# A change to a kernel

A Trainium2 kernel in raw Bass. Each change is traced through the code before it is run; then its result is given, and at the end why.

## The inputs

From the reference program:

~~~python
D_MODEL = 1024
BATCH = 1
SEQ = 512
DEPTH = 2
CONV_GROUPS = 8
CONV_GROUP_DIM = 64
CONV_DIM = CONV_GROUPS * CONV_GROUP_DIM
CONV_WIDTH = 3
GLA_HEADS = 4
GLA_DK = 64
GLA_DV = 128
GLA_RANK = 16
GLA_TAU = 16.0
GLA_CHUNK = 64
SWA_HEADS = 8
SWA_KV_HEADS = 2
SWA_HEAD_DIM = 64
SWA_WINDOW = 128
SWA_BLOCK = 128
ROPE_THETA = 500000.0
ROPE_DIM = SWA_HEAD_DIM // 4
N_BRANCHES = 3
BRANCH_WIDTH = 512
D_FF = 4 * D_MODEL
NORM_EPS = 1e-6
SPLITS = (CONV_DIM, CONV_DIM, CONV_DIM,
          GLA_HEADS * GLA_DK, GLA_HEADS * GLA_DK, GLA_HEADS * GLA_DV, GLA_HEADS * GLA_DV, GLA_RANK,
          SWA_HEADS * SWA_HEAD_DIM, SWA_KV_HEADS * SWA_HEAD_DIM, SWA_KV_HEADS * SWA_HEAD_DIM,
          N_BRANCHES * D_MODEL)
N_IN = sum(SPLITS)
kernel_name = "hybrid_conv_gla_swa_parallel_gated"
_drawn_inputs = setup_inputs
def setup_inputs(seed: int = 0) -> dict:
    key = jax.random.key(seed)
    ks = jax.random.split(key, 20)
    f32 = jnp.float32
    nrm = lambda k, shape, scale: jax.random.normal(k, shape, f32) * scale
    x = jax.random.normal(ks[0], (BATCH, SEQ, D_MODEL), f32)
    positions = jnp.broadcast_to(jnp.arange(SEQ, dtype=jnp.int32)[None, :], (BATCH, SEQ))
    return {
        "x": x,
        "positions": positions,
        "norm1_w": 1.0 + nrm(ks[1], (DEPTH, D_MODEL), 0.02),
        "w_in": nrm(ks[2], (DEPTH, D_MODEL, N_IN), D_MODEL ** -0.5),
        "conv_w": nrm(ks[3], (DEPTH, CONV_WIDTH, CONV_DIM), CONV_WIDTH ** -0.5),
        "conv_b": nrm(ks[4], (DEPTH, CONV_DIM), 0.02),
        "gla_wa2": nrm(ks[5], (DEPTH, GLA_RANK, GLA_HEADS * GLA_DK), GLA_RANK ** -0.5),
        "gla_ba": nrm(ks[6], (DEPTH, GLA_HEADS * GLA_DK), 0.1),
        "gla_onorm_w": 1.0 + nrm(ks[7], (DEPTH, GLA_DV), 0.02),
        "q_norm_w": 1.0 + nrm(ks[8], (DEPTH, SWA_HEAD_DIM), 0.02),
        "k_norm_w": 1.0 + nrm(ks[9], (DEPTH, SWA_HEAD_DIM), 0.02),
        "sinks": nrm(ks[10], (DEPTH, SWA_HEADS), 0.5),
        "w_branch": nrm(ks[11], (DEPTH, N_BRANCHES, BRANCH_WIDTH, D_MODEL), BRANCH_WIDTH ** -0.5),
        "w_o": nrm(ks[12], (DEPTH, D_MODEL, D_MODEL), D_MODEL ** -0.5),
        "norm2_w": 1.0 + nrm(ks[13], (DEPTH, D_MODEL), 0.02),
        "w_up": nrm(ks[14], (DEPTH, D_MODEL, D_FF), D_MODEL ** -0.5),
        "w_down": nrm(ks[15], (DEPTH, D_FF, D_MODEL), D_FF ** -0.5),
    }
def setup_inputs(seed=0):
    import zlib
    import numpy as np
    out = dict(_drawn_inputs(seed))
    spreads = {}
    factors = {'conv_b': 4.375,
     'gla_ba': 2.973,
     'gla_onorm_w': 6.801,
     'q_norm_w': 8.0,
     'k_norm_w': 8.0,
     'sinks': 56.848}
    for name, (base, spread) in spreads.items():
        noise = np.random.default_rng([zlib.crc32(name.encode()), seed]).standard_normal(out[name].shape)
        drawn = base * np.exp(spread * noise) if base else spread * noise
        out[name] = __import__('jax').numpy.asarray(drawn.astype(out[name].dtype))
    for name, factor in factors.items():
        out[name] = (out[name] * factor).astype(out[name].dtype)
    return out
~~~

## The kernel

This version passes the check below. Parts that the changes do not touch are left out, as marked.

~~~python
import concourse.bass as bass
from concourse import mybir
from contextlib import ExitStack
import numpy as np
D_MODEL, SEQ, DEPTH = 1024, 512, 2
P = 128
KT = D_MODEL // P
TT = SEQ // P
CONV_DIM, GLA_HEADS, GLA_DK, GLA_DV, GLA_RANK, GLA_CHUNK = 512, 4, 64, 128, 16, 64
SWA_HEADS, SWA_KV, SWA_DIM = 8, 2, 64
N_BRANCH, BRANCH_W, D_FF = 3, 512, 4096
BK = BRANCH_W // P
# ... lines 13 to 54 left out
PE_ORDER = """gq0.0 gq1.0 UT0 UT1 gk0.0 UT2 UT3 gk1.0 gq0.1 gq1.1 NROW gk0.1 gk1.1 kva0 kva1 kva2 kva3 sq0.012 AT sq0.3 sq1.0 ZA
sq1.123 sq2 sq3 gv0 gv1.01 KT0 gv1.23 gv2 gv3.012 KT1 ATT0 gv3.3 KD QT0 gr0.0 ATT1 QT1 gr0.1 QT2 gr0.2 SC0 QT3 gr0.3
gr1.01 SC1 KV0 gr1.23 PT0 gr2.01 KV1 PV0 gr2.23 gr3.0 PT1 SC2 gr3.12 SC3 gr3.3 GO0 cx0.0 GO1 PV1 cx0.1 cx1.0 PT2 cx1.1
# ... lines 58 to 73 stand in the diff
up22 up23 dn28 dn29 dn30 dn31 dn32 dn33 dn34 dn35 dn36 dn37 dn38 dn39 dn40 dn41 up24 up25 up26 up27 up28 up29 up30
up31 dn42 dn43 dn44 dn45 dn46 dn47 dn48 dn49 dn50 dn51 dn52 dn53 UT4 UT5 UT6 UT7 dn54 dn55""".split()
ACT_LATE = """+wo3 +wo4 +wo5 wc0 +wo6 wc1 wc2 +wo7 wc3 +wo8 wc4 wh1 +wo9 wh2 wc5 +wo10 wh3 +wo11 +wo12 +wo13 +up0 V0 V1 V2 V3 +up1
sq0 V4 +up2 +up3 sq2 sq1 V5 V6 sq3 V7 rl0 hh0 +up4 rl1 rl2 rl3 +up5 hh1 +up6 +up7 hh2 hh3 rl4 dh0 rl5 +dn0 hh4 +dn1
# ... lines 78 to 98 left out
for _u in PROJ + GATES + [u for u in MLP if u.startswith("up")]:
    _kind, _i = step_of(_u)
# ... lines 101 to 107 left out
ACC_BANKS = {}
for _u in LAYER:
    _kind, _i = step_of(_u)
    if _kind in TOKEN_KINDS:
# ... lines 112 to 122 left out
    elif _kind in ("gq", "gk"):
# ... lines 124 to 136 left out
FILL = {}
def add_fills(layer, words):
    for word in words:
        FILL[layer, word] = len(FILL)
for _l in range(DEPTH):
    for _word in PE_ORDER:
        _name = pieces_of(_word)[0]
        _kind, _i = step_of(_name)
        if _name in UNIT or (_kind == "UT" and _l == 0):
# ... lines 146 to 153 stand in the diff
    if _l < DEPTH - 1:
        add_fills(_l + 1, [f"UT{k}" for k in range(KT // 2, KT)])
X_TILES = [(0, 1), (2, 1), (1, 1), (3, 1), (0, 0), (1, 0), (2, 0), (3, 0)]
X_RIGHT = TT
PC = dict(cw=0, cb=12, ba=16, on=18, qn=19, kn=19 + SWA_DIM, sink=19 + 2 * SWA_DIM)
# ... lines 159 to 165 stand in the diff
PI_1, PI_2 = 6.28125, 0.001934051513671875
PI_3 = TWO_PI - PI_1 - PI_2
ROUND = 1.5 * 2.0 ** 23
def hybrid_trunk(nc, x, x_cols, positions, params, w_in, gla_wa2, w_branch, w_o, w_up, w_down, norms, consts, gmask, out):
    f32, f32r, i32 = mybir.dt.float32, mybir.dt.float32r, mybir.dt.int32
    ALU, ACT, AX = mybir.AluOpType, mybir.ActivationFunctionType, mybir.AxisListType
    ctx = ExitStack()
    with ctx:
        TILE = 2048
        BASE = -(-nc.sbuf_base // 64) * 64
        def at(name, tile, shape, dt=f32, extra=0):
            return nc.alloc_sbuf_tensor_at(name, [P] + shape, dt, offset=BASE + tile * TILE + extra)
# ... lines 178 to 205 left out
              (at("mixed_s1_lo", 72, [BK, SEQ], f32r)[:, :, 2 * P:], at("mixed_s1_hi", 56, [BK, SEQ], f32r)[:, :, 2 * P:])]
        m11, m12, m21, m22 = (mixed[:, BK * half:BK * half + BK, 2 * P * row:2 * P * row + 2 * P] for row in range(2) for half in range(2))
        mixed_diff = at("mixed_diff", 92, [BK, 2 * P])[:]
# ... lines 209 to 215 stand in the diff
        vd = at("swa_v", 90, [TT, SWA_KV, SWA_DIM])
        pT = at("probs_keys", 91, [2, 4, P])
        th = [at(f"gla_gate_tanh{i}", (93, 98)[i], [SEQ]) for i in range(2)]
# ... lines 219 to 239 left out
        def after(name, shape, dt=f32):
            nonlocal o
            t = nc.alloc_sbuf_tensor_at(name, [P] + shape, dt, offset=BASE + o)
# ... lines 243 to 249 stand in the diff
        raw_ga = after("raw_ga", [KT, GLA_RANK])
        small = after("small", [64])
        nw = after("norm_weights", [2 * DEPTH * KT])
        stat = after("stat", [3, TT * HEADS_Q])
        stat_i = after("stat_bits", [TT * HEADS_Q], i32)
# ... lines 255 to 265 left out
        sso = after("squares_o_sums", [TT, GLA_HEADS])
        fo = after("factors_o", [TT, GLA_HEADS])
        xss = after("squares_x_sums", [TT])
        rsq2 = after("rsqrt_tokens_mlp_sq", [TT])
        rsq2_minus = after("rsqrt_tokens_mlp_sq_minus", [TT])
# ... lines 271 to 277 stand in the diff
        bank = [ctx.enter_context(nc.psum_tensor(f"bank{i}", [P, SEQ], f32)) for i in range(4)]
        def sem(name):
            return ctx.enter_context(nc.semaphore(name))
        in_full, masks_full, pos_full, gm_full, nw_full, par_full, out_full = map(
            sem, "in_full masks_full pos_full gm_full nw_full par_full out_full".split())
        x_full = [sem(f"x_full{i}") for i in range(TT)]
        x_right = [sem(f"x_right{i}") for i in range(TT)]
        xc_full = [sem(f"x_columns_full{i}") for i in range(KT)]
        raw_full = [sem(f"raw_full{i}") for i in range(2)]
        raw_free = [sem(f"raw_free{i}") for i in range(2)]
        down_full = [sem(f"down_full{i}") for i in range(PAIRS)]
        down_free = [sem(f"down_free{i}") for i in range(PAIRS)]
        sum_3_full = [sem(f"sum_3_full{i}") for i in range(PAIRS)]
        sum_1_full = [sem(f"sum_1_full{i}") for i in range(PAIRS)]
        again_full = [sem(f"again_full{i}") for i in range(PAIRS)]
        sum_2_full = [sem(f"sum_2_full{i}") for i in range(PAIRS)]
        sum_4_full = [sem(f"sum_4_full{i}") for i in range(PAIRS)]
        acc_free = [sem(f"acc_free{i}") for i in range(4)]
        bank_free = [sem(f"bank_free{i}") for i in range(4)]
        (par_free, hi_done, lo_done, unit_done, tile_done, bank_full, ready0, rs_ready, a_ready, ga_ready,
# ... lines 298 to 313 stand in the diff
        def ahead(l, u):
            n = unit_at(l, u) + AHEAD
            return (n // UNITS, LAYER[n % UNITS]) if n < DEPTH * UNITS else None
# ... lines 317 to 357 left out
        def tile_ready(engine, l, key, t):
            banks = ACC_BANKS[key]
            if t < len(banks) - 1:
                engine.wait_ge(tile_done, l * TILES + TILE_OF[key] + t + 1)
            elif len(banks) == TT:
                engine.wait_ge(unit_done, unit_at(l, key + "3") + 1 + UNIT_CREDIT)
            else:
                kind = {"w": "wo", "p": "dn"}[key[0]]
                engine.wait_ge(unit_done, unit_at(l, f"{kind}{2 * int(key[1:]) + 1}") + 1 + UNIT_CREDIT)
# ... lines 367 to 371 left out
        def _(sp):
            sp.dma_start(cst[:, 0:CC["scan"]], consts[:, 0:CC["scan"]]).then_inc(in_full, 16)
# ... lines 374 to 392 left out
            sp.dma_start(raw[0][:, KT // 2:, :], rows(w_in, 0, KT // 2 * P, KT // 2, COL["gq"], SLAB_COLS)).then_inc(first_full, 16)
# ... lines 394 to 398 left out
            for l in range(DEPTH):
# ... lines 400 to 421 left out
                for g in range(N_BRANCH):
                    for half in range(2):
                        if g == 1:
                            blocks_in(0, half, w_o[l])
                        first = 8 * g + 4 * half
# ... lines 427 to 451 left out
        def _(pe):
            pe.sem_inc(unit_done, UNIT_CREDIT)
            pe.wait_ge(ready0, 1)
            def open_bank(l, name):
                f = FILL[l, name]
                pe.wait_ge(bank_free[f % 4], f // 4 + 1)
                return bank[f % 4]
# ... lines 459 to 485 left out
            def token_unit(l, u, left_h, left_l, tiles=range(TT), ready=None, ready_at=None):
# ... lines 487 to 493 left out
                for t in tiles:
# ... lines 495 to 497 left out
                    for row in range(2):
                        k = 2 * part + row
                        to = acc[t][:, 0:cols]
# ... lines 501 to 507 left out
            def product(l, u, tiles):
                kind, number = step_of(u)
                pair, i = number % 2, use_of(l, u)[1]
                key = f"{'w' if kind == 'wo' else 'p'}{number // 2}"
                n = l * QUARTERS + number // 14
                h, lo = wh_rows[unit_at(l, u) % SPLIT], wl_rows[unit_at(l, u) % SPLIT]
                if tiles[0] == 0:
# ... lines 515 to 519 left out
                    else:
                        ready, first = ((hid_ready, 8 * n), (hid_ready, 8 * n + 4), (sums_ready, 4 * n), (sums_ready, 4 * n),
                                        (diff_ready, 4 * n), (sums_ready, 4 * n), (hid_ready, 8 * n + 4))[i]
                        pe.wait_ge(ready, first + 2 * pair + 2)
                for t in tiles:
                    if pair == 0:
                        open_acc(l, key, t)
                    to = acc[ACC_BANKS[key][t]]
# ... lines 528 to 563 left out
            for l in range(DEPTH):
                for step in PE_ORDER if l else PE_FIRST + PE_ORDER[PE_ORDER.index("kva0"):]:
# ... lines 566 to 586 left out
                    elif kind == "ZA":
                        for pair in range(2):
                            b = open_bank(l, word + "ab"[pair])
                            pe.wait_ge(ga_ready, l + 1)
                            nc.tensor.matmul(b[:], wa2[:, pair * P:(pair + 1) * P], gaT[0:GLA_RANK, :],
                                             start=True, stop=True).then_inc(bank_full, 1)
                    elif kind in ("KD", "QT"):
# ... lines 594 to 599 left out
                        last.then_inc(bank_full, 1)
                    elif kind == "KT":
# ... lines 602 to 605 left out
                        last.then_inc(bank_full, 1)
                    elif kind == "ATT":
                        both = [open_bank(l, word + half) for half in "ab"]
                        pe.wait_ge(gla_qk, l * 2 + i + 1)
                        for t in range(TT):
                            for odd, c in ((0, 0), (1, 1), (0, 1), (1, 0)):
# ... lines 612 to 615 left out
                                if t == TT - 1 and odd != c:
                                    last.then_inc(bank_full, 1)
                    elif kind == "KV":
# ... lines 619 to 621 left out
                        for t in (3, 0, 1, 2):
                            for odd, h in ((0, 0), (1, 1), (0, 1), (1, 0)):
# ... lines 624 to 630 left out
                                if t == 2 and odd != h:
                                    last.then_inc(bank_full, 1)
                    elif kind == "GO":
# ... lines 634 to 643 left out
                        for c in range(4 * i, 4 * i + 4):
                            to = slice(GLA_CHUNK * (c % 2), GLA_CHUNK * (c % 2 + 1))
                            for pair in range(2 if c else 0):
                                at_o = slice((c // 2 % 2 * 2 + pair) * P, (c // 2 % 2 * 2 + pair + 1) * P)
                                for odd in range(2):
# ... lines 649 to 653 left out
                                    if c % 4 == 3 and pair == 1:
                                        last.then_inc(bank_full, 1)
                    elif kind == "YT":
# ... lines 657 to 660 left out
                        last.then_inc(bank_full, 1)
                    elif kind == "SC":
# ... lines 663 to 665 left out
                        first = 0 if n else P
                        for j in range(2):
                            for odd in range(2):
                                r = SWA_DIM * odd
                                last = nc.tensor.matmul(
                                    both[odd][:, j * 2 * P + first:(j + 1) * 2 * P],
                                    sq[r:r + SWA_DIM, 2 * half + j, n * P:(n + 1) * P],
                                    kd[r:r + SWA_DIM, (n - 1) * P + first:(n + 1) * P], start=True, stop=True)
                                if j == 1:
# ... lines 675 to 685 stand in the diff
                        def weighted(kv, cur):
                            r = SWA_DIM * kv
# ... lines 688 to 698 stand in the diff
                def gates(g, first):
                    for half in range(2):
                        for kind, i in gate_steps(g, half):
                            if kind == "gate":
                                if i >= first:
# ... lines 704 to 714 left out
                for step in PE_LATE:
                    word, pieces = pieces_of(step)
                    kind, i = step_of(word)
                    if kind == "V":
                        if i < KT // 2:
                            pe.wait_ge(x_left_added, 32 * (l + 1))
# ... lines 721 to 725 left out
                    elif l < DEPTH - 1:
                        transposed_x(l + 1, word, x_upd, 16 * l + 8 + X_RIGHT)
        @block.scalar
        def _(act):
            act.dma_start(nw[:], norms).then_inc(nw_full, 16)
# ... lines 731 to 737 stand in the diff
                return bank[f % 4], bank_free[f % 4]
            def split_high(l, u):
                if step_of(u)[0] in BLOCK_KINDS:
# ... lines 741 to 752 left out
                nc.scalar.activation(split_view(True, u, l), raw_view(u), ACT.Copy).then_inc(hi_done, 1)
# ... lines 754 to 756 left out
            def norm_high(l, name, second):
# ... lines 758 to 764 left out
                nc.scalar.activation(uh[:, k, :], b[:], ACT.Copy, scale=nw[:, col:col + 1]).then_inc(u_hi, 1)
# ... lines 766 to 769 left out
            def sum_high(l, i):
                act.wait_ge(ws_val, l * 4 + (4 if i else 1))
                nc.scalar.activation(ws[i][1], ws_sum[i], ACT.Copy, scale=0.5).then_inc(ws_hi, 1)
            act.wait_ge(ready0, 1)
            nc.scalar.activation(junk[:, 0:1], zero_col, ACT.Sin)
            act.wait_ge(angle_ready, 1)
            nc.scalar.activation(sin8[:], angle[:, 0], ACT.Sin)
            nc.scalar.activation(angle[:, 2], angle[:, 0], ACT.Sin, scale=0.5).then_inc(sines_ready, 1)
            def first_high(u, k):
                return nc.scalar.activation(split_view(True, u)[:, k], raw_view(u)[:, k], ACT.Copy)
            act.wait_ge(first_full, 16)
            first_high("gq0", slice(KT // 2, KT)).then_inc(first_hi, 1)
# ... lines 782 to 784 left out
            first_high("gq1", slice(KT // 2, KT)).then_inc(first_hi, 1)
            for k in range(KT // 2):
                if k == KT // 2 - 1:
                    act.wait_ge(raw_full[0], 16)
                    first_high("gq0", slice(0, KT // 2)).then_inc(hi_done, 1)
                norm_high(0, f"UT{k}", 0)
            first_high("gq1", slice(0, KT // 2)).then_inc(hi_done, 1)
            split_high(0, "gk0")
            for l in range(DEPTH):
                for word in ACT_ORDER:
# ... lines 795 to 800 left out
                    elif kind == "ss":
                        if l:
                            act.wait_ge(x_upd, 16 * (l - 1) + 8 + max(X_TILES.index((i, half)) for half in range(2)) + 1)
# ... lines 804 to 823 left out
                    elif kind == "gv":
                        a, free = tile_ready(act, l, "gv", i)
                        nc.scalar.activation(vt[:, i, :], a[:], ACT.Copy, scale=rst[:, i:i + 1]).then_inc(free, 1)
# ... lines 827 to 832 left out
                    elif kind == "gate":
                        act.wait_ge(gate_scaled, l * 24 + i + 1)
                        nc.scalar.activation(gt[:, i, :], gt[:, i, :], ACT.Tanh, scale=0.5).then_inc(gate_ready, 1)
                    elif kind == "cb":
                        act.wait_ge(conv_val, l * 4 + i + 1)
                        nc.scalar.activation(yh[:, i, :], conv[i % 2][:], ACT.Copy).then_inc(conv_hi, 1)
# ... lines 839 to 851 left out
                    elif kind == "ZB":
# ... lines 853 to 856 left out
                        nc.scalar.activation(gb[:], b_end[:], ACT.Exp, scale=-1.0 / 16).then_inc(gla_exps, 1)
                    elif kind == "KT":
                        b, free = filled(l, word)
                        nc.scalar.activation(kendT[:, i].rearrange("p t n -> p (t n)"), b[:], ACT.Copy).then_inc(free, 1)
                        nc.scalar.drain().then_inc(kendT_ready, 1)
                    elif kind in ("KD", "QT"):
                        b, free = filled(l, word)
                        nc.scalar.activation(kd[:] if kind == "KD" else sq[:, i, :], b[:], ACT.Copy).then_inc(free, 1)
                        nc.scalar.drain().then_inc(qT_ready, 1)
                    elif kind == "GO":
                        if i:
                            act.wait_ge(yo_summed, l * 4 + 2)
                        for odd in range(2):
                            b, free = filled(l, word + "ab"[odd])
                            o4 = b[:].rearrange("p (t k n) -> p t k n", t=2, k=2)
                            nc.scalar.activation(yo[i][:, :, odd::2, :], o4, ACT.Copy)
                            nc.scalar.activation(sqo[odd][:], o4, ACT.Square).then_inc(free, 1)
                            nc.scalar.drain().then_inc(yo_sq, 1)
                    elif kind == "YT":
                        b, _ = filled(l, word)
# ... lines 877 to 900 stand in the diff
                        for odd in range(2):
                            r = slice(SWA_DIM * odd, SWA_DIM * (odd + 1))
                            last = nc.scalar.activation(
                                yh[r, 8 + 2 * half:10 + 2 * half, n * P:(n + 1) * P],
                                b[r, 2 * odd * P:(2 * odd + 2) * P].rearrange("p (j c) -> p j c", j=2), ACT.Copy)
                        last.then_inc(pv_hi, 1)
                for g in range(N_BRANCH):
                    for half in range(2):
                        for kind, i in gate_steps(g, half):
                            if kind == "gate" and i >= 4:
                                split_ahead(l, f"gate{i}")
                                act.wait_ge(gate_scaled, l * 24 + i + 1)
                                nc.scalar.activation(gt[:, i % 4, :], gt[:, i % 4, :], ACT.Tanh, scale=0.5).then_inc(gate_ready, 1)
                            elif kind == "br":
# ... lines 915 to 918 left out
                                if g == N_BRANCH - 1:
                                    act.wait_ge(mixed_done, l * 8 + i % 8 + 1)
                                    nc.scalar.activation(yh[:, i % 8, :], mixed[:, i % 8, :], ACT.Copy, scale=0.5).then_inc(mx_hi, 1)
                for word in ACT_LATE:
# ... lines 923 to 935 left out
                    elif kind == "sq":
                        act.wait_ge(x_upd, 16 * l + (6, 8, 6, 8)[i])
                        if i < 2:
                            act.wait_ge(x_left_added, 32 * (l + 1))
# ... lines 940 to 942 left out
                    elif kind == "wc":
# ... lines 944 to 946 left out
                        nc.scalar.activation(g, a[:], ACT.Copy).then_inc(free, 1)
                        nc.scalar.drain().then_inc(wg_ready, 1)
# ... lines 949 to 953 left out
                    elif kind == "hh":
                        if k < BK:
                            nc.scalar.activation(h11[0][:, k, :], hid[:, k, 0:2 * P], ACT.Copy).then_inc(hid_hi, 1)
                        else:
                            nc.scalar.activation(h2[0][:, k - BK, :], hid[:, k, :], ACT.Copy).then_inc(hid_hi, 1)
                    elif kind == "dh":
                        act.wait_ge(diff_val, l * QUARTERS + i + 1)
                        nc.scalar.activation(hd[0][:], hd_sum[:], ACT.Copy).then_inc(diff_hi, 1)
                    elif kind == "sh":
                        act.wait_ge(sums_val, l * QUARTERS * BK + i + 1)
                        nc.scalar.activation(hs[0][:, i % BK], hs_sum[:, i % BK], ACT.Copy).then_inc(sums_hi, 1)
        @block.gpsimd
        def _(pool):
            for l in range(DEPTH):
                for use in range(USES):
# ... lines 969 to 978 left out
                    for pair in range(PAIRS):
                        b11, b12, b21, b22 = blocks(pair)
                        pool.wait_ge(down_full[pair], (n + 1) * 32)
                        pool.dma_start(b12, b22, accum_op=ALU.add).then_inc(sum_3_full[pair], 16)
# ... lines 983 to 1020 left out
        def _(dve):
# ... lines 1022 to 1028 left out
            def filled(l, name):
                f = FILL[l, name]
                dve.wait_ge(bank_full, f + 1)
                return bank[f % 4], bank_free[f % 4]
# ... lines 1033 to 1121 left out
            for l in range(DEPTH):
                for word in DVE_ORDER:
# ... lines 1124 to 1207 left out
                    elif kind == "ZA":
                        for pair in range(2):
                            b, free = filled(l, word + "ab"[pair])
                            V.tensor_scalar(gb[:, pair, :], b[:], par[:, PC["ba"] + pair:PC["ba"] + pair + 1], None,
                                            ALU.add).then_inc(free, 1)
# ... lines 1213 to 1252 left out
                        V.tensor_tensor(kin[:, i, :], gk[:, i, :], kin[:, i, :], ALU.mult)
                        V.drain()
                        V.tensor_tensor(gk[:, i, :], gk[:, i, :], gb[:, i, :], ALU.mult).then_inc(gla_qk, 1)
# ... lines 1256 to 1262 stand in the diff
                        be, free_e = filled(l, word + "a")
                        bo, free_o = filled(l, word + "b")
                        V.tensor_copy(S[:, i, 0, :], be[:, 0:P])
# ... lines 1266 to 1274 left out
                    elif kind == "GO":
                        for odd in range(2):
                            dve.wait_ge(yo_sq, l * 4 + 2 * i + odd + 1)
                            V.tensor_reduce(sso[:, 2 * i:2 * i + 2, odd::2], sqo[odd][:], AX.X, ALU.add).then_inc(yo_summed, 1)
# ... lines 1279 to 1292 left out
                    elif kind == "YT":
                        b, free = filled(l, word)
                        dve.wait_ge(gla_hi, l * 4 + i + 1)
                        V.scalar_tensor_tensor(out=yl[:, 4 + i, :], in0=b[:], scalar=par[:, PC["on"]:PC["on"] + 1],
# ... lines 1297 to 1312 stand in the diff
                        V.drain()
                        V.tensor_scalar(neg4[buf], m4, -1.0, None, ALU.mult)
                        V.tensor_tensor(d4[buf], sink, m4, ALU.subtract)
                        V.drain().then_inc(scores_ready, 1)
                    elif kind == "SM":
                        dve.wait_ge(exps_ready, l * 8 + i + 1)
                        V.tensor_tensor(den4[i % 2], sum4[i % 2], es4[i % 2], ALU.add)
# ... lines 1320 to 1325 stand in the diff
                        dve.wait_ge(pv_hi, l * 8 + i + 1)
                        for odd in range(2):
                            r = slice(SWA_DIM * odd, SWA_DIM * (odd + 1))
                            at_y = (r, slice(8 + 2 * half, 10 + 2 * half), slice(n * P, (n + 1) * P))
                            last = V.tensor_tensor(yl[at_y], b[r, 2 * odd * P:(2 * odd + 2) * P].rearrange("p (j c) -> p j c", j=2),
# ... lines 1331 to 1336 left out
                def mixed_low(d):
                    dve.wait_ge(mx_hi, l * 8 + d + 1)
                    V.scalar_tensor_tensor(out=yl[:, d, :], in0=mixed[:, d, :], scalar=0.5, in1=yh[:, d, :].bitcast(f32),
                                           op0=ALU.mult, op1=ALU.subtract).then_inc(mx_ready, 1)
                def sum_low(i):
                    dve.wait_ge(ws_hi, l * 4 + i + 1)
                    V.scalar_tensor_tensor(out=ws[i][0], in0=ws_sum[i], scalar=0.5, in1=ws[i][1].bitcast(f32),
                                           op0=ALU.mult, op1=ALU.subtract).then_inc(ws_ready, 1)
                for g in range(N_BRANCH):
                    final = g == N_BRANCH - 1
                    for half in range(2):
                        first = 8 * g + 4 * half
                        for kind, i in gate_steps(g, half):
# ... lines 1350 to 1360 left out
                            dve.wait_ge(gate_ready, l * 24 + i + 1)
                            a, free = done(dve, l, f"br{i}")
                            V.scalar_tensor_tensor(out=T[i % 2], in0=gt[:, i % 4, :], scalar=1.0, in1=a[:],
                                                   op0=ALU.add, op1=ALU.mult).then_inc(free, 1)
                            V.drain()
                            V.tensor_tensor(mixed[:, i % 8, :], mixed[:, i % 8, :], T[i % 2], ALU.add)
                            if final:
                                V.drain().then_inc(mixed_done, 1)
                                if i % 8 == BK - 1:
                                    V.tensor_tensor(mixed_diff, m21, m11, ALU.subtract).then_inc(ws_val, 1)
# ... lines 1371 to 1377 left out
                def down_sums(q, place, t):
                    i, last = PRODUCT[place], q == QUARTERS - 1
                    a, free = tile_ready(dve, l, f"p{PRODUCTS * q + place}", t)
                    if i in (1, 5, 6):
                        row, half = {1: (0, 0), 5: (0, 1), 6: (1, 0)}[i]
                        scaled_into_x(row, t, half, a[:]).then_inc(free, 1)
                        if last and i != 5:
                            V.drain().then_inc(x_upd, 1)
                        return
                    if last and i == 3:
                        scaled_into_x(0, t, 1, a[:])
                        scaled_into_x(1, t, 1, a[:]).then_inc(free, 1)
                        V.drain().then_inc(x_upd, 2)
# ... lines 1391 to 1394 left out
                    else:
                        V.tensor_tensor(g, g, a[:], ALU.add).then_inc(free, 1)
# ... lines 1397 to 1428 left out
                def branch_fold(i):
                    g1, g6, _, g7 = (g[:] for g in gsum)
                    if i == 1:
                        dve.wait_ge(wg_ready, l * 6 + 4)
                        V.tensor_tensor(g7, g7, g6, ALU.add).then_inc(g_full, 1)
# ... lines 1434 to 1436 left out
                for word in DVE_LATE:
# ... lines 1438 to 1447 left out
                    elif kind == "ws":
# ... lines 1449 to 1453 left out
                        V.drain().then_inc(ws_val, 3)
# ... lines 1455 to 1485 left out
                    elif kind == "dl":
                        dve.wait_ge(diff_hi, l * QUARTERS + i + 1)
                        V.tensor_tensor(hd[1][:], hd_sum[:], hd[0][:].bitcast(f32), ALU.subtract).then_inc(diff_ready, 4)
# ... lines 1489 to 1506 left out
def constants():
    c = np.zeros((P, N_CONST), np.float32)
    p = np.arange(P)
    c[p, CC["ident"] + p] = 1.0
# ... lines 1511 to 1522 stand in the diff
    a = {k: np.asarray(v) for k, v in inputs.items()}
    def cols(w):
# ... lines 1525 to 1533 left out
        np.broadcast_to(sinks, (DEPTH, P, SWA_HEADS))], axis=2)
    norms = np.concatenate([a["norm1_w"], a["norm2_w"]]).reshape(2 * DEPTH * KT, P).T
    consts, gmask = constants()
# ... lines 1537 to 1549 left out
~~~

## The check

Each version is built for the chip and then run in the instruction-level simulator with its race detector on. The run must end, and the outputs must be finite and agree with the reference within bounds. A version can fail by a data race, a semaphore race, a deadlock, NaN or inf, wrong values, a read of memory that it has not written, or a refusal by the build. The simulator fills memory that was never written with NaN and refuses most reads of bytes that still belong to an earlier tile. The race detector takes semaphore waits and drains, with what follows from them, as order. Queue order serves between TensorE's matmuls and transposes, except in the row-tile case below; on another engine it does not order a compute instruction's write after an earlier compute instruction's read, whatever the distance. It also counts as data races, when nothing orders them, two engines on one PSUM bank and 32-partition quadrant, reads included; two matmuls from different row tiles of one tiling mode into one bank and quadrant; and two Pool instructions in which different Q7 cores both read or both write the same 16 partitions, the cores being counted from each operand's start partition. A wait on an engine's compute instruction covers its earlier compute instructions. Most reads of SBUF or PSUM bytes last written under another tensor's name are refused, padding included.

## Change 1, to the kernel above

~~~diff
--- before.py
+++ after.py
@@ -58,16 +58,16 @@
 cx2.0 PV2 cx2.1 cx3 cc0.0 PT3 SC4 cc0.1 PV3 SC5 YT0 cc1 cc2 cc3.0 YT1 PT4 cc3.1 SC6 YT2 PV4 cb0 PT5 YT3 cb1.0 SC7 PV5
 cb1.1 cb2 PT6 cb3 PV6 gate0.0 PT7 gate0.1 gate1.0 PV7 gate1.1 gate2 gate3""".split()
 PE_FIRST = "gq0.0 gq1.0 gq0.1 gq1.1 gk0 gk1.0 UT0 NROW gk1.1".split()
-ACT_ORDER = """+gk1 UT0 UT1 ss0 UT2 UT3 ss1 ss2 ss3 +kva0 +kva1 attz +kva2 +kva3 +sq0 +sq1 +sq2 kva0 kva1 kva2 kva3 +sq3 +gv0 ZA +gv1
-+gv2 sq0 sq1 sq2 sq3 ZB +gv3 KT0 +gr0 +gr1 +gr2 gv0 gv1 KT1 gv2 KD +gr3 gv3 QT0 QT1 QT2 QT3 +cx0 SC0 SM0 SC1 +cx1 PT0
-SM1 PV0 +cx2 gr0 PT1 gr1 gr2 SC2 gr3 +cx3 GO0 SC3 SM2 GO1 +cc0 SM3 PV1 PT2 mz1 +cc1 mz2 mz0 mz3 PV2 +cc2 +cc3 PT3 SC4
-+cb0 YT0 PV3 SM4 +cb1 SC5 +cb2 SM5 YT1 PT4 +cb3 YT2 PV4 SC6 +gate0 PT5 YT3 SM6 cb0 PV5 +gate1 SC7 +gate2 PT6 SM7 cb1
-cb2 +gate3 PV6 PT7 +br0 cb3 gate0 PV7 +br1 gate1 +br2 gate2 gate3""".split()
+ACT_ORDER = """+gk1 UT0 UT1 ss0 UT2 UT3 ss1 ss2 ss3 +kva0 +kva1 attz +kva2 +kva3 +sq0 +sq1 +sq2 kva0 kva1 kva2 kva3 ptz +sq3 +gv0 ZA +gv1
++gv2 sq0 sq1 sq2 sq3 ZB +gv3 KT0 +gr0 +gr1 +gr2 gv0 gv1 KT1 gv2 KD +gr3 gv3 QT0 QT1 QT2 QT3 +cx0 SC0 SM0 SC1 +cx1
+SM1 PV0 +cx2 gr0 gr1 gr2 SC2 gr3 +cx3 GO0 SC3 SM2 GO1 +cc0 SM3 PV1 mz1 +cc1 mz2 mz0 mz3 PV2 +cc2 +cc3 SC4
++cb0 YT0 PV3 SM4 +cb1 SC5 +cb2 SM5 YT1 +cb3 YT2 PV4 SC6 +gate0 YT3 SM6 cb0 PV5 +gate1 SC7 +gate2 SM7 cb1
+cb2 +gate3 PV6 +br0 cb3 gate0 PV7 +br1 gate1 +br2 gate2 gate3""".split()
 DVE_ORDER = """+gk1 UT0 UT1 UT2 UT3 RN +kva0 NROW gk0 +kva1 +kva2 gk1 +kva3 +sq0 +sq1 +sq2 kva0 kva1 kva2 kva3 +sq3 AT +gv0 ZA ZB
-+gv1 sq0 sq1 sq2 sq3 +gv2 X0 +gv3 QS +gr0 QM +gr1 X1 QR +gr2 ATT0 +gr3 ATT1 SC0 +cx0 SM0 SC1 KV0 SM1 +cx1 KV1 PV0 +cx2
-gr0 SC2 gr1 gr2 SC3 gr3 +cx3 SM2 GO0 SM3 cx0 GO1 OS YG0 cx1 YG1 +cc0 +cc1 cx2 +cc2 PV1 PV2 cx3 +cc3 SC4 cc0 ct0 SM4
-SC5 +cb0 YT0 +cb1 cc1 PV3 SM5 cc2 +cb2 YT1 cc3 SC6 +cb3 YT2 PV4 SM6 cv0 +gate0 YT3 ct1 SC7 cl0 ct2 SM7 PV5 cv1 cv2
-+gate1 +gate2 cl1 ct3 +gate3 PV6 cv3 cl2 +br0 cl3 gate0 PV7 gate1 +br1 gate2 +br2 gate3""".split()
++gv1 sq0 sq1 sq2 sq3 +gv2 X0 +gv3 QS +gr0 QM +gr1 X1 QR +gr2 ATT0 +gr3 ATT1 SC0 +cx0 SM0 SC1 KV0 SM1 +cx1 PT0 KV1 PV0 +cx2
+gr0 PT1 SC2 gr1 gr2 SC3 gr3 +cx3 SM2 GO0 SM3 cx0 GO1 OS YG0 PT2 cx1 YG1 +cc0 +cc1 cx2 +cc2 PV1 PV2 cx3 +cc3 PT3 SC4 cc0 ct0 SM4
+SC5 +cb0 YT0 +cb1 cc1 PV3 SM5 cc2 +cb2 YT1 PT4 cc3 SC6 +cb3 YT2 PV4 SM6 cv0 PT5 +gate0 YT3 ct1 SC7 cl0 ct2 SM7 PV5 cv1 cv2
++gate1 +gate2 PT6 cl1 ct3 +gate3 PV6 cv3 cl2 +br0 PT7 cl3 gate0 PV7 gate1 +br1 gate2 +br2 gate3""".split()
 PE_LATE = """wo0 wo1 wo2 wo3 wo4 wo5 wo6 wo7 wo8 wo9 wo10 wo11 wo12 V0 V1 V2 V3 wo13 up0.0 V4 V5 V6 V7 up1.0 up2.0 up3.0 up0.1
 up1.1 up2.1 up3.1 up4 up5 up6 up7 dn0 dn1 dn2 dn3 dn4 dn5 dn6 dn7 dn8 dn9 dn10 dn11 dn12 dn13 up8 up9 up10 up11 up12
 up13 up14 up15 dn14 dn15 dn16 dn17 dn18 dn19 dn20 dn21 dn22 dn23 dn24 dn25 dn26 dn27 up16 up17 up18 up19 up20 up21
@@ -146,8 +146,6 @@
             continue
         if _kind in ("KV", "SC", "ZA", "ATT", "GO"):
             add_fills(_l, [f"{_word}a", f"{_word}b"])
-        elif _kind == "PT":
-            add_fills(_l, [f"{_word}cur"] if _i % TT == 0 else [f"{_word}prev", f"{_word}cur"])
         else:
             add_fills(_l, [_word])
     add_fills(_l, [f"V{k}" for k in range(KT)])
@@ -159,7 +157,7 @@
 N_PARAMS = 19 + 2 * SWA_DIM + SWA_HEADS
 ROPE_HALF = SWA_DIM // 4 // 2
 CC = dict(ident=0, invf=128, ones=136, scan=137, swam=649)
-N_CONST = 905
+N_CONST = 777
 HEADS_Q = SWA_HEADS + SWA_KV
 PARAM_DMAS = 3
 TWO_PI = 6.283185307179586
@@ -209,7 +207,7 @@
         ws_sum = (mixed_diff, m11, m12, m21)
         vt = at("gla_v_tokens", 72, [TT, SEQ])
         attm = at("gla_att", 76, [GLA_HEADS, TT, P])
-        sm = [at(f"probs{i}", 80 + 2 * i, [4, 2 * P]) for i in range(2)]
+        sm = [at(f"probs{i}", 80 + 2 * i, [4, P]) for i in range(2)]
         gt = at("gate_tanh", 80, [4, SEQ])
         sq = at("swa_q", 84, [4, SEQ])
         kd = at("swa_k", 88, [SEQ])
@@ -243,7 +241,8 @@
             o += -(-4 * int(np.prod(shape)) // 64) * 64
             return t
         cst = after("consts", [N_CONST])
-        gm = after("gla_mask", [P], i32)
+        masks = after("masks", [3, P], i32)
+        gm, keys_of = masks[:, 0], masks[:, 1:]
         par = after("params", [N_PARAMS])
         wa2 = nc.alloc_sbuf_tensor_at("wa2", [GLA_RANK, 256], f32, offset=BASE + o)
         o += 1024
@@ -271,7 +270,8 @@
         ident, ones = cst[:, 0:P], cst[:, CC["ones"]:CC["ones"] + 1]
         invf = cst[:, CC["invf"]:CC["invf"] + ROPE_HALF]
         scanm = cst[:, CC["scan"]:CC["scan"] + SEQ]
-        swam = cst[:, CC["swam"]:CC["swam"] + 2 * P]
+        swam = cst[:, CC["swam"]:CC["swam"] + P]
+        in_block_before = swam.bitcast(i32)
         neg4, d4, sum4, es4, den4 = ([small[:, 8 * i + 4 * j:8 * i + 4 * j + 4] for j in range(2)] for i in range(5))
         m4, one_col, zero_col = small[:, 40:44], small[:, 45:46], small[:, 46:47]
         acc = [ctx.enter_context(nc.psum_tensor(f"acc{i}", [P, SEQ], f32)) for i in range(4)]
@@ -298,16 +298,16 @@
          z_biased, softplus_ready, b_ready, gla_exps, gla_qk, kva_read, sq_sq, sq_summed, v_ready, gr_tanh, rg_ready,
          kendT_ready, att_ready, states_ready, yo_sq, yo_summed, ytok_ready, gla_hi, ygla_ready, q_roped, qT_ready,
          conv_val, conv_hi, yconv_ready, pv_hi, yswa_ready, scores_ready, exps_ready, den_ready,
-         probs_ready, pprev_ready, pcur_ready, gate_scaled, gate_ready, mixed_done, mx_hi, mx_ready, x_upd,
+         probs_ready, probs_T_ready, gate_scaled, gate_ready, mixed_done, mx_hi, mx_ready, x_upd,
          x_summed, u_hi, u_ready, hid_val, hid_hi, hid_ready, sums_val, sums_hi, sums_ready, diff_val, diff_hi,
-         diff_ready, ws_val, ws_hi, ws_ready, wg_ready, g_full, x_left_added, x_right_added, angle_ready, sines_ready, first_full, first_hi, first_lo) = map(sem, """
+         diff_ready, ws_val, ws_hi, ws_ready, wg_ready, g_full, x_left_added, x_right_added, angle_ready, sines_ready, first_full, first_hi, first_lo, probs_T_zero) = map(sem, """
          par_free hi_done lo_done unit_done tile_done bank_full ready0 rs_ready a_ready ga_ready
          z_biased softplus_ready b_ready gla_exps gla_qk kva_read sq_sq sq_summed v_ready gr_tanh rg_ready
          kendT_ready att_ready states_ready yo_sq yo_summed ytok_ready gla_hi ygla_ready q_roped qT_ready
          conv_val conv_hi yconv_ready pv_hi yswa_ready scores_ready exps_ready den_ready
-         probs_ready pprev_ready pcur_ready gate_scaled gate_ready mixed_done mx_hi mx_ready x_upd
+         probs_ready probs_T_ready gate_scaled gate_ready mixed_done mx_hi mx_ready x_upd
          x_summed u_hi u_ready hid_val hid_hi hid_ready sums_val sums_hi sums_ready diff_val diff_hi
-         diff_ready ws_val ws_hi ws_ready wg_ready g_full x_left_added x_right_added angle_ready sines_ready first_full first_hi first_lo""".split())
+         diff_ready ws_val ws_hi ws_ready wg_ready g_full x_left_added x_right_added angle_ready sines_ready first_full first_hi first_lo probs_T_zero""".split())
         UNIT_CREDIT = SPLIT
         def unit_at(l, u):
             return l * UNITS + UNIT[u]
@@ -675,11 +675,10 @@
                                     last.then_inc(bank_full, 1)
                     elif kind == "PT":
                         pe.wait_ge(probs_ready, l * 8 + i + 1)
-                        for cur in ((0, 1) if i % TT else (1,)):
-                            b = open_bank(l, word + ("cur" if cur else "prev"))
-                            for h in range(4):
-                                last = nc.tensor.transpose(b[:, h * P:(h + 1) * P], sm[i % 2][:, h, cur * P:(cur + 1) * P], ident)
-                            last.then_inc(bank_full, 1)
+                        b = open_bank(l, word)
+                        for h in range(4):
+                            last = nc.tensor.transpose(b[:, h * P:(h + 1) * P], sm[i % 2][:, h, :], ident)
+                        last.then_inc(bank_full, 1)
                     elif kind == "PV":
                         half, n = i // TT, i % TT
                         b = open_bank(l, word)
@@ -688,11 +687,10 @@
                             return nc.tensor.matmul(b[r:r + SWA_DIM, 2 * kv * P:(2 * kv + 2) * P], vd[:, n - 1 + cur, kv, :],
                                                     pT[:, cur, 2 * kv:2 * kv + 2, :].rearrange("p h c -> p (h c)"),
                                                     start=cur == 0 or n == 0, stop=cur == 1)
+                        pe.wait_ge(probs_T_ready, l * 8 + i + 1)
                         if n:
-                            pe.wait_ge(pprev_ready, l * 6 + half * 3 + n)
                             for kv in range(SWA_KV):
                                 weighted(kv, 0)
-                        pe.wait_ge(pcur_ready, l * 8 + i + 1)
                         for kv in range(SWA_KV):
                             last = weighted(kv, 1)
                         last.then_inc(bank_full, 1)
@@ -731,7 +729,7 @@
             act.dma_start(pos_i[:], positions).then_inc(pos_full, 16)
             for k in range(KT // 2, KT // 2 + 2):
                 act.dma_start(xc[:, k, :], x_cols[k * P:(k + 1) * P]).then_inc(xc_full[k], 16)
-            act.dma_start(gm[:], gmask).then_inc(gm_full, 16)
+            act.dma_start(masks[:].rearrange("p c n -> p (c n)"), gmask).then_inc(gm_full, 16)
             def filled(l, name):
                 f = FILL[l, name]
                 act.wait_ge(bank_full, f + 1)
@@ -877,24 +875,20 @@
                         nc.scalar.activation(yh[:, 4 + i, :], b[:], ACT.Copy, scale=par[:, PC["on"]:PC["on"] + 1]).then_inc(gla_hi, 1)
                     elif kind == "SC":
                         act.wait_ge(scores_ready, l * 8 + i + 1)
-                        keys = slice(0, 2 * P) if i % TT else slice(P, 2 * P)
                         buf = i % 2
                         for h in range(4):
-                            nc.scalar.activation(sm[buf][:, h, keys], sm[buf][:, h, keys], ACT.Exp,
+                            nc.scalar.activation(sm[buf][:, h, :], sm[buf][:, h, :], ACT.Exp,
                                                  bias=neg4[buf][:, h:h + 1], accum_out=sum4[buf][:, h:h + 1])
                         nc.scalar.activation(es4[buf], d4[buf], ACT.Exp).then_inc(exps_ready, 1)
                     elif kind == "SM":
                         act.wait_ge(den_ready, l * 8 + i + 1)
-                        keys = slice(0, 2 * P) if i % TT else slice(P, 2 * P)
                         for h in range(4):
-                            last = nc.scalar.activation(sm[i % 2][:, h, keys], sm[i % 2][:, h, keys], ACT.Copy,
+                            last = nc.scalar.activation(sm[i % 2][:, h, :], sm[i % 2][:, h, :], ACT.Copy,
                                                         scale=den4[i % 2][:, h:h + 1])
                         last.then_inc(probs_ready, 1)
-                    elif kind == "PT":
-                        for cur in ((0, 1) if i % TT else (1,)):
-                            b, free = filled(l, word + ("cur" if cur else "prev"))
-                            nc.scalar.activation(pT[:, cur].rearrange("p h c -> p (h c)"), b[:], ACT.Copy).then_inc(free, 1)
-                            nc.scalar.drain().then_inc(pcur_ready if cur else pprev_ready, 1)
+                    elif kind == "ptz":
+                        nc.scalar.activation(pT[:].rearrange("p c h n -> p (c h) n"),
+                                             zero_col.unsqueeze(2).broadcast_to([P, 2 * 4, P]), ACT.Copy).then_inc(probs_T_zero, 1)
                     elif kind == "PV":
                         b, _ = filled(l, word)
                         half, n = i // TT, i % TT
@@ -1256,7 +1250,7 @@
                     elif kind == "ATT":
                         for odd in range(2):
                             b, free = filled(l, word + "ab"[odd])
-                            V.copy_predicated(attm[:, 2 * i + odd], gm[:].unsqueeze(1).broadcast_to([P, TT, P]),
+                            V.copy_predicated(attm[:, 2 * i + odd], gm.unsqueeze(1).broadcast_to([P, TT, P]),
                                               b[:].rearrange("p (t n) -> p t n", t=TT)).then_inc(free, 1)
                             V.drain().then_inc(att_ready, 1)
                     elif kind == "KV":
@@ -1297,16 +1291,22 @@
                                                in1=yh[:, 4 + i, :].bitcast(f32), op0=ALU.mult, op1=ALU.subtract).then_inc(free, 1)
                         V.drain().then_inc(ygla_ready, 1)
                     elif kind == "SC":
-                        first, buf = 0 if i % TT else P, i % 2
+                        buf = i % 2
                         if i >= 2:
-                            dve.wait_ge(bank_full, FILL[l, f"PT{i - 2}cur"] + 1)
+                            dve.wait_ge(bank_full, FILL[l, f"PT{i - 2}"] + 1)
                         for odd in range(2):
                             b, free = filled(l, word + "ab"[odd])
-                            V.tensor_tensor(sm[buf][:, 2 * odd:2 * odd + 2, first:],
-                                            b[:].rearrange("p (j c) -> p j c", j=2)[:, :, first:],
-                                            swam.unsqueeze(1).broadcast_to([P, 2, 2 * P])[:, :, first:], ALU.add).then_inc(free, 1)
-                        V.drain()
-                        V.tensor_reduce(m4, sm[buf][:, :, first:], AX.X, ALU.max)
+                            to, keys = sm[buf][:, 2 * odd:2 * odd + 2, :], b[:].rearrange("p (j c) -> p j c", j=2)
+                            if i % TT:
+                                V.tensor_copy(to, keys[:, :, P:])
+                                V.drain()
+                                V.copy_predicated(to, in_block_before.unsqueeze(1).broadcast_to([P, 2, P]),
+                                                  keys[:, :, 0:P]).then_inc(free, 1)
+                            else:
+                                V.tensor_tensor(to, keys[:, :, P:], swam.unsqueeze(1).broadcast_to([P, 2, P]),
+                                                ALU.add).then_inc(free, 1)
+                        V.drain()
+                        V.tensor_reduce(m4, sm[buf][:], AX.X, ALU.max)
                         V.drain()
                         sink = par[:, PC["sink"] + i // TT * 4:PC["sink"] + i // TT * 4 + 4]
                         V.tensor_tensor(m4, m4, sink, ALU.max)
@@ -1320,6 +1320,14 @@
                         V.drain()
                         V.reciprocal(den4[i % 2], den4[i % 2])
                         V.drain().then_inc(den_ready, 1)
+                    elif kind == "PT":
+                        b, free = filled(l, word)
+                        dve.wait_ge(probs_T_zero, l + 1)
+                        for cur in ((0, 1) if i % TT else (1,)):
+                            last = V.copy_predicated(pT[:, cur], keys_of[:, cur].unsqueeze(1).broadcast_to([P, 4, P]),
+                                                     b[:].rearrange("p (h n) -> p h n", h=4))
+                        last.then_inc(free, 1)
+                        V.drain().then_inc(probs_T_ready, 1)
                     elif kind == "PV":
                         b, free = filled(l, word)
                         half, n = i // TT, i % TT
@@ -1511,12 +1519,11 @@
     c[:, CC["ones"]] = 1.0
     half = ROPE_HALF
     c[:, CC["scan"]:CC["scan"] + SEQ] = np.arange(SEQ) % GLA_CHUNK != 0
-    key = np.arange(2 * P)[None, :]
-    c[:, CC["swam"]:CC["swam"] + 2 * P] = np.where((key > p[:, None]) & (key <= p[:, None] + P), 0.0, -3.0e38)
+    c[:, CC["swam"]:CC["swam"] + P] = np.where(p[None, :] <= p[:, None], 0.0, -3.0e38)
     freq = np.float32(500000.0) ** (-np.arange(0, 2 * half, 2, dtype=np.float32) / np.float32(2 * half))
     c[:, CC["invf"]:CC["invf"] + half] = freq[None, :]
     g = (p[None, :] >= p[:, None]) & (p[None, :] // GLA_CHUNK == p[:, None] // GLA_CHUNK)
-    return c, g.astype(np.int32)
+    return c, np.concatenate([g, p[None, :] < p[:, None], p[None, :] >= p[:, None]], axis=1).astype(np.int32)
 def kernel(**inputs):
     import concourse.bacc as _bacc
     from concourse.bass_utils import run_bass_kernel_spmd as _run
~~~

### Trace

1. The hunks in order.
- `ACT_ORDER` loses PT0 to PT7 and gains `ptz` after `kva3`. `DVE_ORDER` gains PT0 to PT7.
- Each PT takes one PSUM fill, not one or two.
- `N_CONST` is 777; `swam` is 128 columns; `sm[i]` is [4, P]; `masks` [3, P] i32 replaces `gm`; `in_block_before` is `swam` read as i32.
- `pprev_ready` and `pcur_ready` go; `probs_T_ready` and `probs_T_zero` come.
- PE PT makes four transposes into one bank; PV waits once.
- ACT loads `masks`; SC and SM cover 128 columns; `ptz` zeroes `pT`.
- DVE SC merges two key blocks; the new PT scatters through masks; `constants()` follows.

2. Is one column per key residue enough? The old mask allowed key > p and key <= p+128 in 256 columns. For p=0 that is previous 1..127 and current 0; for p=64, previous 65..127 and current 0..64; for p=127, current 0..127 only. Column j is live exactly once: current for j<=p, previous for j>p. Maximum, exponential sum and denominator run over the same set.

3. DVE SC, i=1: `tensor_copy(to, keys[:, :, P:])`, drain, then `copy_predicated` from `keys[:, :, 0:P]`. The predicate is 0.0 (bits 0) for j<=p and -3e38 (nonzero bits) for j>p, so the previous block lands where step 2 asks. At i=0 and i=4 the PE writes only columns `P:` of each j, and only `keys[:, :, P:]` is read, so no unwritten PSUM is touched. The added mask gives -3e38, which Exp turns into 0. The predicate is a negative integer where set, which is sound if the test is for nonzero; the Trainium skill does not say how it is tested.

4. Are the SC accesses ordered? Write, drain, predicated write; odd=1 uses another half of `sm`; a drain precedes `tensor_reduce`. `free` rides on the last reader of each bank. Reuse of `sm[buf]` waits for `FILL[l, f"PT{i - 2}"]`, a name that `add_fills(_l, [_word])` now creates.

5. PT orientation. After the transpose the partition is the key and the column the query. `keys_of[:, 0]` is `p[None, :] < p[:, None]`, query < key, the previous block; `keys_of[:, 1]` is query >= key, current. These mirror step 2. The h order and the `2 * kv:2 * kv + 2` slice are unchanged. Elsewhere `pT` must be zero, and the same complement stays untouched by every PT, so one zeroing per layer serves unless another buffer overwrites those bytes.

6. Shapes and operands. `keys_of[:, cur]` is [P, P], broadcast to [P, 4, P]; output and `b` are [P, 4, 128]. The data come from PSUM and the mask from SBUF, so there is one PSUM input, as the PSUM page demands. `ptz` writes [P, 8, 128] from a broadcast `zero_col`, which an earlier ACT Sin already reads after `ready0`. The DMA of `masks` is 384 columns against a 3*128 host array; `gm` is now an AP and loses its `[:]` at ATT.

7. Who writes the masks before the first read? ACT's DMA with `gm_full`; the DVE wait is left out, but ATT0 reads this same tensor under that DMA before PT0. `swam` starts at 649, so its 128 columns end at 777, equal to `N_CONST`. Its load line is left out.

8. `pT` hazards. PE order has PV0 before PT1, PV1 before PT2, PV3 before PT4, PV6 before PT7. DVE PT(i) waits for the PT(i) fill, which covers PV(i-1) reads. PV waits `l * 8 + i + 1` on the drain after DVE PT, and DVE has waited `probs_T_zero >= l + 1`, so the ACT zeros are ordered too. `last.then_inc(free)` covers both reads of the bank.

9. What else lies at tiles 91 and 92? `pT` is 4096 bytes, tiles 91-92; `vd` ends at 90 and `th[0]` starts at 93. `mixed_diff` covers 92-93. Its layer 0 readers precede the final `x_upd` that ACT waits on in `ss`, so `ptz` of layer 1 is behind them. Other tenants between `ptz` and PT0 are in omitted allocation lines, and this cannot be settled.

10. Slots, from GO0a=0: GO0b, GO1a, GO1b, PV1=4, PT2, PV2, PT3=7, SC4a/b, PV3=10, SC5a/b, YT0=13, YT1, PT4=15, SC6a/b, YT2=18, PV4=19, PT5=20, YT3, SC7a/b, PV5=24, PT6, PV6, PT7=27, PV7. Each needs the fill four earlier freed. SC4b needs PT2, SC5a PT3, PV4 PT4, PV5 PT5: DVE frees every one before it needs the later fill. YT1 needs PV3, and DVE has PV3 before YT1. Earlier, PV0 needs KV0b, PT1 needs PT0, SC3b needs PT1; all are in DVE order.

11. Does a DVE item ahead of PT wait on something behind PV? gr0 needs PE `gr3.0`, which precedes PT1. GO0 and SM3 need ACT GO0 and SC3, which follow fills already openable. cv0 needs cb0, before PT5; cv2 needs cb2, before PT6.

12. Split buffers: `+br0` now precedes PT7. PE interleaves `up0.0` ... `up3.0 up0.1`, so at least four split slots exist and `+br0` needs gate0 at the latest. `gate0.1` comes before PV7, and PT7 on the PE needs only SM7 and SC7b. `+cc3` needs cx3, `+cx1` gr1, `+cx2` gr2, `+gate2` cb2; all precede their PT on the PE. No cycle appears.

13. Gates reuse tile 80: DVE gate0 follows DVE PT7, whose bank wait covers the last `sm` read. Removed ACT blocks took their drains and both old semaphores with them, and no printed wait still names them. Growth is 512 bytes net, with no total available.

14. Nothing printed fails. The riskiest new access is the early `ptz` write and the zeros' survival to PT0; `dve.wait_ge(probs_T_zero, l + 1)` with the `bank_full` wait in `filled` closes its printed part, while hidden neighbours at tiles 91-92 remain the doubt. If they wrote those bytes between `ptz` and PV7, a data race, a refused read or wrong values could result. The forecast is a pass.

Verdict before the run: it passes the check (chance of passing: 82 in 100).

### Result

The version passed the check. It also gave the right result on a Trainium2 chip.

## Why change 1 passed

A near version failed with a semaphore race:

~~~text
SemaphoreRace: DVE (I-12717) waits for semaphore $103 gm_full >= 16, which can be met by Activation (I-9310) (incremented it to 16) and also by Activation (I-9311) (incremented it to 32): on hardware the wait may pass after either.
~~~

From that version to this one:

~~~diff
--- before.py
+++ after.py
@@ -242,6 +242,6 @@
             return t
         cst = after("consts", [N_CONST])
-        gm = after("gla_mask", [P], i32)
-        keys_of = after("block_masks", [2, P], i32)
+        masks = after("masks", [3, P], i32)
+        gm, keys_of = masks[:, 0], masks[:, 1:]
         par = after("params", [N_PARAMS])
         wa2 = nc.alloc_sbuf_tensor_at("wa2", [GLA_RANK, 256], f32, offset=BASE + o)
@@ -730,6 +730,5 @@
             for k in range(KT // 2, KT // 2 + 2):
                 act.dma_start(xc[:, k, :], x_cols[k * P:(k + 1) * P]).then_inc(xc_full[k], 16)
-            act.dma_start(gm[:], gmask[:, 0:P]).then_inc(gm_full, 16)
-            act.dma_start(keys_of[:], gmask[:, P:].rearrange("p (c n) -> p c n", c=2)).then_inc(gm_full, 16)
+            act.dma_start(masks[:].rearrange("p c n -> p (c n)"), gmask).then_inc(gm_full, 16)
             def filled(l, name):
                 f = FILL[l, name]
@@ -1252,5 +1251,5 @@
                         for odd in range(2):
                             b, free = filled(l, word + "ab"[odd])
-                            V.copy_predicated(attm[:, 2 * i + odd], gm[:].unsqueeze(1).broadcast_to([P, TT, P]),
+                            V.copy_predicated(attm[:, 2 * i + odd], gm.unsqueeze(1).broadcast_to([P, TT, P]),
                                               b[:].rearrange("p (t n) -> p t n", t=TT)).then_inc(free, 1)
                             V.drain().then_inc(att_ready, 1)
~~~

PT's new predicates enter with `gm` in one tensor, `masks`, filled by one DMA: `act.dma_start(masks[:].rearrange("p c n -> p (c n)"), gmask).then_inc(gm_full, 16)`. That line keeps the load safe. `gm_full` has one 16-count producer there, so reaching 16 means that all three masks have landed, for ATT and later for PT, which DVE runs after ATT0.

The near version loaded `gm` and `keys_of` with two DMAs, each adding 16 to `gm_full`. Its message names DVE I-12717 waiting for 16, a value that Activation I-9310 or I-9311 could supply; these are likely the two `dma_start` lines. The DMA page agrees: DMAs need not complete in issue order, and increments from two in flight on one semaphore can mix, so 16 need not mean that `gm` has landed. The deciding rule stands in the message and on that page. Merging the load removes the second increment and leaves the existing threshold right.

The other risk was the PT move to DVE. There `dve.wait_ge(probs_T_zero, l + 1)` orders ACT's zeroing before the predicated writes, and PV waits for `probs_T_ready` at `l * 8 + i + 1`.

The trace in hindsight. Steps 7 and 8 decided the case: the masks share ATT's DMA, and the `pT` writes lie between `probs_T_zero` and `probs_T_ready`. Step 7 never asked whether `gm_full` has a single increment, the point on which the near version failed. The DVE wait on it, the neighbours at tiles 91 and 92 (step 9), the needs of cv0 and cv2 (step 11) and the split slot count (step 12) rest on left-out lines. Step 3 left open how a predicate with the sign bit set is tested. The simulator pass settles the neighbour, deadlock and predicate doubts for the simulator; the right result on the chip supports the predicate there as well.

To carry over. When a change adds constant data beside an existing DMA load, count the increments on its semaphore against each wait: two DMAs adding 16 each leave a wait for 16 ambiguous unless the second increment is ordered after the wait or after the first increment, while one DMA over both parts keeps it exact.
